# A change to a kernel

A Trainium2 kernel in raw Bass. Each change is traced through the code before it is run; then its result is given, and at the end why.

## The inputs

From the reference program:

~~~python
D_MODEL = 1024
BATCH = 1
SEQ = 256
DEPTH = 2
GRID_W = 64
CTX_LEN = 256
N_MIXERS = 2
N_HEADS = 16
N_KV_HEADS = 4
HEAD_DIM = D_MODEL // N_HEADS
GROUP = N_HEADS // N_KV_HEADS
Q_DIM = N_HEADS * HEAD_DIM
KV_DIM = N_KV_HEADS * HEAD_DIM
WINDOW = 128
BLOCK = 128
ROPE_THETA = 10000.0
ROPE_QUARTER = HEAD_DIM // 4
CONV_WIDTH = 3
D_FF = 2816
N_MOD = 9
RMS_EPS = 1e-6
NEG_INF = -1e30
HALF_STEP = 0.5
DEPTH_2 = 1
HEAD_DIM_2 = 64
ROPE_DIM = HEAD_DIM_2 // 4
ROPE_THETA_2 = 500000.0
NORM_EPS = 1e-6
ATTN_SCALE = HEAD_DIM_2 ** -0.5
NSA_HEADS = 8
NSA_GROUPS = 2
NSA_REP = NSA_HEADS // NSA_GROUPS
CMP_LEN = 32
CMP_STRIDE = 16
CMP_HIDDEN = 256
SEL_BLOCK = 64
SEL_TOPN = 8
WINDOW_2 = 512
WIN_QBLOCK = 128
NSA_QCHUNK = 64
MOBA_HEADS = 8
MOBA_BLOCK = 256
MOBA_TOPK = 3
MOBA_QCHUNK = 16
PAD_MULT = 256
D_FF_2 = ((-(-8 * D_MODEL // 3)) + 255) // 256 * 256
PLE_DIM = 256
IN_COLS = sum(IN_SPLITS)
IN_CUTS = tuple(int(c) for c in np.cumsum(IN_SPLITS)[:-1])
def setup_inputs(seed=0):
    out = dict(first_inputs(seed))
    for name, value in second_inputs(seed + 1).items():
        if name != "x":
            out[name + "_2"] = value
    return out
def setup_inputs(seed=0):
    import zlib
    import numpy as np
    out = dict(_drawn_inputs(seed))
    spreads = {}
    factors = {'attn_sink': 8.0,
     'nsa_q_gain_2': 7.18,
     'nsa_kc_gain_2': 8.0,
     'nsa_ks_gain_2': 8.0,
     'nsa_kw_gain_2': 8.0,
     'nsa_pe_k_2': 8.0,
     'nsa_pe_v_2': 3.951,
     'moba_q_gain_2': 7.178,
     'moba_k_gain_2': 8.0,
     'g_ple_2': 3.98}
    for name, (base, spread) in spreads.items():
        noise = np.random.default_rng([zlib.crc32(name.encode()), seed]).standard_normal(out[name].shape)
        drawn = base * np.exp(spread * noise) if base else spread * noise
        out[name] = __import__('jax').numpy.asarray(drawn.astype(out[name].dtype))
    for name, factor in factors.items():
        out[name] = (out[name] * factor).astype(out[name].dtype)
    return out
~~~

## The kernel

This version passes the check below. Parts that the changes do not touch are left out, as marked.

~~~python
from collections import namedtuple
from contextlib import ExitStack
import concourse.bass as bass
from concourse import mybir
F32 = mybir.dt.float32
F32R = mybir.dt.float32r
I32 = mybir.dt.int32
ALU = mybir.AluOpType
ACT = mybir.ActivationFunctionType
P = 128
D = 1024
NC = D // P
S = 256
# ... lines 14 to 21 left out
UNIT = 2048
# ... lines 23 to 32 left out
COLS = (slice(0, S), slice(S, T2))
BOTH = slice(0, T2)
APART = (6, 7, 7)
Unit = namedtuple("Unit", "phase ul src at elems cols")
def weight_units():
    units, first = [], {}
    def phase(name, ul, elems, src=None, at=0, cols=COLS[X]):
        first[name] = len(units)
        for n in ul:
            units.append(Unit(name, n, src or name, at + n, elems, cols))
    def ffn(f, gu, dn):
        n0, n1 = FFN_HALVES
        if f < 3:
            k = APART[f]
            phase(f"gu{f}ax", range(k), UNIT, gu)
            phase(f"gu{f}az", range(k), UNIT, gu, cols=COLS[Z])
            phase(f"gu{f}a", range(k, n0), UNIT, gu, cols=BOTH)
            phase(f"dn{f}a", range(NC), n0 * P, dn + "a", cols=BOTH)
            phase(f"gu{f}b", range(n1), UNIT, gu, n0, BOTH)
            phase(f"dn{f}bx", range(NC), n1 * P, dn + "b")
            phase(f"dn{f}bz", range(NC), n1 * P, dn + "b", cols=COLS[Z])
        else:
            phase(f"gu{f}a", range(n0), UNIT, gu)
            phase(f"dn{f}a", range(NC), n0 * P, dn + "a")
            phase(f"gu{f}b", range(n1), UNIT, gu, n0)
            phase(f"dn{f}b", range(NC), n1 * P, dn + "b")
    ffn(0, "gu00", "dn00")
    phase("conv_cux", range(NC), UNIT, "conv_cu")
    phase("conv_cuz", range(NC), UNIT, "conv_cu", cols=COLS[Z])
    phase("conv_b", range(NC // 2), UNIT, cols=BOTH)
    phase("conv_outx", range(NC // 2), UNIT, "conv_out")
    phase("conv_outz", range(NC // 2), UNIT, "conv_out", cols=COLS[Z])
    ffn(1, "gu01", "dn01")
    ffn(2, "gu10", "dn10")
    phase("attn_kvx", range(2), UNIT, "attn_kv")
    phase("attn_q", range(NC // 2), UNIT)
    phase("attn_kvz", range(2), UNIT, "attn_kv", cols=COLS[Z])
    phase("attn_o", range(NC // 2), UNIT)
    ffn(3, "gu11", "dn11")
    phase("w_in_a", range(8), UNIT)
    phase("w_in_b", range(2), UNIT)
    phase("w_in_c", range(2), UNIT)
    phase("w_in_d", range(8), UNIT)
    phase("w_up", range(4), UNIT)
    phase("w_out", range(4), UNIT)
    ffn(4, "gu2", "dn2")
    phase("ple_proj", range(1), UNIT)
    phase("ple_gate", range(4), UNIT)
    return units, first
UNITS, FIRST = weight_units()
COUNT = {name: sum(u.phase == name for u in UNITS) for name in FIRST}
def phase_units(*names):
    return [u for name in names for u in range(FIRST[name], FIRST[name] + COUNT[name])]
def numbered(units, start=0):
    return {u: start + n for n, u in enumerate(units)}
MOD_OF, made = {}, N_FIRST
for name, n, part in (("gu0a", 2, slice(None)), ("dn0a", 1, slice(None)), ("gu0b", 2, slice(0, 11)),
                      ("dn0bx", 1, slice(0, 6, 2)), ("conv_b", 2, slice(None)), ("conv_outx", 1, slice(0, 2)),
                      ("gu1a", 2, slice(None)), ("dn1a", 1, slice(None)), ("gu1b", 2, slice(0, 11)),
                      ("dn1bx", 1, slice(0, 6, 2)),
                      ("gu2a", 2, slice(None)), ("dn2a", 1, slice(None)), ("gu2b", 2, slice(0, 11)),
                      ("dn2bx", 1, slice(0, 6, 2))):
    for u in phase_units(name)[part]:
        MOD_OF[u] = range(made, min(made + n, N_MODS))
        made = MOD_OF[u].stop
assert made == N_MODS
def mods_by(u):
    return sum(len(g) for v, g in MOD_OF.items() if v < u)
GU = [f"gu{f}{h}" for f in range(5) for h in "ab"] + [f"gu{f}a{s}" for f in range(3) for s in "xz"]
# ... lines 102 to 111 stand in the diff
    return 2 * i if i < 7 else i + 6
def build(nc, t, out, vec_at):
    pe, dve, act, sp, pool = nc.tensor, nc.vector, nc.scalar, nc.sync, nc.gpsimd
    mem = ExitStack()
    def sb(name, shape, dt=F32, stack=None):
        return (stack or mem).enter_context(nc.sbuf_tensor(name, list(shape), dt))
    def sem(name):
        return nc.alloc_semaphore(name)
    n_vec = t["vecs"].shape[1]
    vecs = sb("vecs", [P, n_vec])
    mats = sb("mats", [P, 4, P])
# ... lines 123 to 130 stand in the diff
    sq = sb("sq", [P, 2, T2])
    ssum = sb("ssum", [P, 2, T2])
    tok = sb("tok", [P, 9])
    stats = sb("stats", [P, 5, 64])
    y = sb("y", [P, NC, T2])
    mod_raw = [sb(f"mod_raw{j}", [P, D]) for j in range(2)]
    mod_sb = sb("mod_sb", [P, N_MODS, 2])
    cond = sb("cond", [P, NC, 32])
    ab = sb("ab", [P, 2, NC, 2])
    ps_g = mem.enter_context(nc.psum_tensor("ps_g", [P, 4, 512], F32))
    ps_s = mem.enter_context(nc.psum_tensor("ps_s", [P, 4, 512], F32))
    ring = [gate_tmp[:, 0, :], gate_tmp[:, 1, :], prod[:, 0, :], prod[:, 1, :]]
    pair_slots = [gate_tmp, prod]
    b1 = ExitStack()
    h1 = [sb(f"h{j}", [P, NC, T2], F32R, b1) for j in range(2)]
    wide = sb("wide", [P, 2, 2, S + 2], F32, b1)
    cond_b = sb("cond_b", [P, 2, D], F32, b1)
    early1 = ExitStack()
    w_first = [y[:].rearrange("p a (b n) -> p (a b) n", n=P).rearrange("p (m k) n -> p m k n", m=4)]
    w_first += [sb(f"w_first{n}", [P, 4, NC, P], F32, early1)[:] for n in range(1, 4)]
    early1.close()
    apart = ExitStack()
    sb("skip0", [P, NC, T2], F32, apart)
    kv_raw = sb("kv_raw", [P, 8 * S], F32, apart)
# ... lines 155 to 160 stand in the diff
    h2 = [sb(f"b2_h{j}", [P, NC, S], F32R, b2) for j in range(2)]
    apart2 = ExitStack()
# ... lines 163 to 174 stand in the diff
    gate_n = sb("gate_n", [P, NC * 24], F32, b2)
    pos_i = sb("pos_i", [P, S], I32, b2)
    early2 = ExitStack()
    to_row = sb("to_row", [P, 4, 32], F32, early2)
    from_row = sb("from_row", [P, NT, P], F32, early2)
    gate_t = sb("gate_t", [24, S], F32, early2)
    hid_t = sb("hid_t", [P, 2, S], F32, early2)
# ... lines 182 to 187 stand in the diff
    v_tok1 = kv_raw[:, 4 * S:8 * S].rearrange("p (a n) -> p a n", a=4)
    yf = y[:].rearrange("p a b -> p (a b)")
    q1 = yf[:, 0:8 * S].rearrange("p (a n) -> p a n", a=8)
    k1 = yf[:, 8 * S:12 * S].rearrange("p (a n) -> p a n", a=2)
    m1 = yf[:, 12 * S:14 * S].rearrange("p (a n) -> p a n", a=2)
    band = mod_raw[0][:].rearrange("p (q n) -> p q n", q=2)
    rope1 = mod_raw[1][:, 0:2 * S].rearrange("p (q n) -> p q n", q=2)
    branch = small[:, 0:48].rearrange("p (q n) -> p q n", q=2)
    hid_c = small[:, 48:168].rearrange("p (k m n) -> p k m n", k=2, m=2)
    kc = small[:, 168:183]
# ... lines 198 to 235 left out
    def stream_of(u):
        return Z if UNITS[u].cols == COLS[Z] else X
# ... lines 238 to 279 left out
    for tile in range(4):
        for qt in range(2):
            n = (qt + 1) * P
            for b in range(3):
                for half in range(2):
# ... lines 285 to 288 left out
                    if b == 0:
                        items2.append(Item(qs, kc[rws, :], 15, causal[:, S + 15 * qt:S + 15 * qt + 15], None, None, wgt,
# ... lines 291 to 318 left out
                          [t_[:, :, n:n + S] for n in (0, S) for t_ in (gate_tmp, sq)],
                          [ps_s[:, 2 + j, :].rearrange("p (a n) -> p a n", a=2) for j in range(2)],
                          [prod[:, :, n:n + S] for n in (0, S)])
    D_UNITS = phase_units("w_in_d")
    STEPS = len(items2) // 2 + 3
    CHUNK0 = NC
    CHUNKS = 2 * NC * (len(D_UNITS) - 1) - CHUNK0
    def step_by(n, chunk):
        return -(-(2 * NC * (n - 1) + chunk - CHUNK0) * STEPS // CHUNKS) + 1
    consts_in = sem("consts_in")
# ... lines 329 to 335 stand in the diff
    raw_in = [sem(f"raw_in{j}") for j in range(2)]
    mod_in = [sem(f"mod_in{j}") for j in range(2)]
    hi_made, lo_made = sem("hi_made"), sem("lo_made")
    half_done, unit_done, evac = sem("half_done"), sem("unit_done"), sem("evac")
    gate_made, half_hi, half_lo = sem("gate_made"), sem("half_hi"), sem("half_lo")
    cond_made = sem("cond_made")
    mod_step, cond_cleared = sem("mod_step"), sem("cond_cleared")
    by_pe, copied_by_pe, first_turned = sem("by_pe"), sem("copied_by_pe"), sem("first_turned")
    first_kept = sem("first_kept")
    first_rows = [ssum[:, Z, :], sq[:, Z, :]]
# ... lines 346 to 360 left out
        sem(n) for n in ("i_scores", "i_top", "i_max", "i_exp", "i_total", "i_sum", "i_normed", "i_turned", "i_copied",
                         "i_out", "i_half", "i_kept", "i_sink"))
    gn_hi, gn_lo = sem("gn_hi"), sem("gn_lo")
    gates_made, rooted, shift_kept, prod_made = (
        sem(n) for n in ("gates_made", "rooted", "shift_kept", "prod_made"))
# ... lines 366 to 369 left out
        sem(n) for n in ("br_logits", "br_rooted", "br_sig", "br_turned", "br_copied", "br_made"))
    r_square, r_summed, r_var, r_std, r_rows, r_spread, r_normed = (
        sem(n) for n in ("r_square", "r_summed", "r_var", "r_std", "r_rows", "r_spread", "r_normed"))
    r_swapped, r_cos, r_sin, r_rotated = (sem(n) for n in ("r_swapped", "r_cos", "r_sin", "r_rotated"))
    c_first, c_hidden, c_turned, c_hid_c, c_second = (
        sem(n) for n in ("c_first", "c_hidden", "c_turned", "c_hid_c", "c_second"))
    kc_copied, vc_copied, kc_squared, kc_summed, kc_var, kc_std, kc_step, kc_swapped, kc_made = (
        sem(n) for n in ("kc_copied", "vc_copied", "kc_squared", "kc_summed", "kc_var", "kc_std", "kc_step",
                         "kc_swapped", "kc_made"))
# ... lines 379 to 381 left out
    def sync_program():
        for dst, src in ((vecs[:], t["vecs"]), (mats[:], t["mats"]), (swap2[:], t["swap2"])):
            sp.dma_start(dst, src).then_inc(consts_in, 16)
        def weights(u):
            unit = UNITS[u]
            if u >= 2:
                sp.wait_ge(lo_made, 2 * (u - 2) + 2)
            sp.dma_start(w_raw[u % 2][:, 0:unit.elems], t[unit.src][unit.at]).then_inc(raw_in[u % 2], 16)
# ... lines 390 to 397 left out
        for u in range(2, len(UNITS)):
# ... lines 399 to 408 left out
    def tensor_program():
# ... lines 410 to 412 left out
                g = 32 * (k % 4)
                mm = pe.matmul(ps_s[g:g + 32, 2 + n % 2, :], cond[:, k, :], w_first[n][:, :, k, :],
                               start=(k < 4), stop=(k >= 4))
            mm.then_inc(by_pe, 1)
        def first_turn(n):
            pe.wait_ge(copied_by_pe, n + 1)
            if n >= 2:
                pe.wait_ge(first_kept, n)
            for m in range(4):
                mm = pe.matmul(ps_g[:, 2 + n % 2, 2 * m:2 * m + 2], first_rows[n % 2][:, m * P:(m + 1) * P],
                               vec("add_groups", 0, 2), start=True, stop=True)
            mm.then_inc(first_turned, 1)
        def first_unit(p):
            w = [w_[0][:].rearrange("p (k n) -> p k n", k=NC) for w_ in (w_hi, w_lo)]
            if p % 2 == 0:
                pe.wait_ge(lo_made, p // 2 + 1)
            pe.wait_ge(n_low[X], p + 1)
            for m in range(2):
                for k in (2 * p, 2 * p + 1):
                    for n, (wp, ap) in enumerate(PARTS):
                        mm = pe.matmul(ps_g[:, m, COLS[X]], w[wp][:, k, m * P:(m + 1) * P], h1[ap][:, k, COLS[X]],
                                       start=(k == 0 and n == 0), stop=(k == NC - 1 and n == 2))
            if p % 2:
                mm.then_inc(unit_done if p == 3 else half_done, 1)
        def first_mods():
            pe.wait_ge(cond_made, 1)
            first_rows_of(0)
# ... lines 440 to 451 left out
        def sums(r, s):
# ... lines 453 to 459 left out
            if r:
                pe.wait_ge(root_made[s], r)
            for n, part in enumerate(summed):
                mm = pe.matmul(mean_of(s), mean, part, start=(n == 0), stop=(n == len(summed) - 1))
            mm.then_inc(sums_done[s], 1)
        def turn_roots():
            pe.wait_ge(root_made[X], sum_in(6) + 1)
            for j in range(2):
                mm = pe.matmul(ps_s[:, Z, j:j + 1], roots[:, j * P:(j + 1) * P], ident[:, 0:1], start=True, stop=True)
            mm.then_inc(tok_turned, 1)
# ... lines 470 to 476 stand in the diff
                if half == 0 and u >= 2:
                    pe.wait_ge(evac, u - 2 if u > FIRST["ple_gate"] else u - 1)
                for m in range(mt):
                    for k in range(half * kc // 2, (half + 1) * kc // 2):
                        if beside is not None:
                            beside((half * mt + m) * kc // 2 + k - half * kc // 2)
                        if ready is not None and m == 0:
                            ready(k)
                        for n, (wp, ap) in enumerate(PARTS):
                            at = own_bank(u)[:, m, :] if one_bank else ps_g[:, 2 * (u % 2) + m, cs]
                            mm = pe.matmul(at, w[wp][:, k, m * P:(m + 1) * P], acts[ap][:, k, cs],
                                           start=(k == 0 and n == 0 and not (one_bank and m)),
# ... lines 489 to 495 stand in the diff
                for k in range(NC):
                    if beside is not None:
                        beside(i * NC + k)
                    for n, (wp, ap) in enumerate(PARTS):
                        mm = pe.matmul(ps_g[:, 2 * (u % 2) + i // 2, S * (i % 2):S * (i % 2) + S],
                                       acts[ap][:, k, i * P:(i + 1) * P], w[wp][:, k, :],
                                       start=(k == 0 and n == 0), stop=(k == NC - 1 and n == 2))
                    if k == NC // 2 - 1 and (i + 1) * P == UNITS[u].cols.stop:
                        mm.then_inc(half_done, 1)
            mm.then_inc(unit_done, 1)
        def feature_phase(name, acts, kc, mt, ready=None, beside=None):
            for n, u in enumerate(phase_units(name)):
                if u == 0:
                    continue
                feature_unit(u, acts, kc, mt, ready if n == 0 else None,
                             None if beside is None else lambda at, n=n: beside(n, at))
        def root_at(i, sums_i):
            def beside(n, at):
                if (n, at) == sums_i:
                    sums(sum_in(i), X)
            return beside
        def norms_at(s, o, i, name):
            sums_o, sums_i = SUMS_AT[name]
            def beside(n, at):
                if (n, at) == sums_o:
                    sums(sum_out(o), s)
                if (n, at) == sums_i:
# ... lines 523 to 549 left out
        def conv():
            feature_phase("conv_cux", h1, NC, 2, normed(1, X), norms_at(Z, 0, 1, "cux"))
            feature_phase("conv_cuz", h1, NC, 2, normed(1, Z))
            feature_phase("conv_b", h1, NC, 2)
            b = HALVED[FIRST["conv_b"]]
# ... lines 555 to 557 left out
        def rotate1(rr, evacuated, src):
# ... lines 559 to 561 left out
            pe.matmul(rotated(rr), swap1, src, start=True, stop=True).then_inc(rot_turned, 1)
# ... lines 563 to 606 left out
        def attn_layer():
# ... lines 608 to 611 left out
            feature_unit(kx, h1, NC, 2, normed(4, X), lambda at: norms(0, at))
            token_unit(vx, h1, lambda at: norms(1, at))
            feature_unit(q[0], h1, NC, 2, None, lambda at: norms(2, at))
            rotate1(0, kx + 1, k_raw[:, :, 0:S])
            feature_unit(q[1], h1, NC, 2, None, lambda at: norms(3, at))
            feature_unit(q[2], h1, NC, 2, None, lambda at: norms(4, at))
# ... lines 618 to 620 left out
            feature_unit(kz, h1, NC, 2, normed(4, Z),
                         lambda at: rotate1(3, q[2] + 1, q_raw[:, 4:6, :]) if at == NC else None)
# ... lines 623 to 630 left out
        def branch_matmuls():
            pe.wait_ge(gn_lo, 1)
            for k in range(NC):
                for n, (wp, ap) in enumerate(PARTS):
                    mm = pe.matmul(ps_s[0:24, 2, 0:S], gn[wp][:, k * 24:(k + 1) * 24], h2[ap][:, k, :],
                                   start=(k == 0 and n == 0), stop=(k == NC - 1 and n == 2))
            mm.then_inc(br_logits, 1)
        def branch_turn():
            pe.wait_ge(br_sig, 1)
            for qt in range(2):
                mm = pe.transpose(ps_s[:, 3, qt * 24:(qt + 1) * 24], gate_t[:, qt * P:(qt + 1) * P], ident[0:24, 0:24])
            mm.then_inc(br_turned, 1)
        def sum_rows(pairs):
            for pair in pairs:
                pe.wait_ge(r_square, pair + 1)
                for j in (2 * pair, 2 * pair + 1):
                    g = 32 * (j % 4)
                    mm = pe.matmul(ps_s[g:g + 32, 0, 0:S], to_row[:, j // 4, :],
                                   ring[pair % 4][:, S * (j % 2):S * (j % 2) + S],
                                   start=(j < 4), stop=(j + 4 >= NT))
            mm.then_inc(r_summed, 1)
        def compress(kv):
            pe.wait_ge(flat_made, 8 * (kv + 1) + 1)
            pe.wait_ge(cw1_in, 16 * 5)
            if not kv:
                pe.wait_ge(tok_kept, 1)
# ... lines 657 to 664 left out
        def spread_rows(pairs, normed_before):
# ... lines 666 to 668 left out
            for n, pair in enumerate(pairs):
# ... lines 670 to 673 left out
        def swap(pairs, n0, normed_before, sines_before):
# ... lines 675 to 677 left out
            for n, pair in enumerate(pairs):
# ... lines 679 to 702 left out
        def kc_swap():
            pe.wait_ge(kc_step, 2)
            pe.matmul(ps_s[:, 1, KC], swap2[:], kc, start=True, stop=True).then_inc(kc_swapped, 1)
        def projections():
            root = root_at(6, (1, 0))
            a, b, c = phase_units("w_in_a"), phase_units("w_in_b"), phase_units("w_in_c")
            for u in a[:4]:
                feature_unit(u, h2, NC, 2, normed(6, X) if u == a[0] else None, lambda at, n=UNITS[u].ul: root(n, at))
# ... lines 711 to 737 left out
            step = attention(att2)
            def attend(chunk):
                if chunk == 0:
                    pe.wait_ge(kc_made, 1)
                    pe.wait_ge(r_rotated, 7)
                    pe.wait_ge(br_made, 1)
                if chunk >= 0:
                    for n in range(chunk * STEPS // CHUNKS, (chunk + 1) * STEPS // CHUNKS):
                        step(n)
            for n, u in enumerate(D_UNITS[1:]):
# ... lines 748 to 754 stand in the diff
                        pe.wait_ge(i_kept, NC + 4 * src + 4)
                    if src == 0:
                        pe.wait_ge(evac, u if u == FIRST["w_up"] else u - 1)
                    for m in range(2):
                        for k in range(4):
                            for n, (wp, ap) in enumerate(PARTS):
                                mm = pe.matmul(ps_g[:, 2 * (u % 2) + m, src * S:(src + 1) * S],
                                               w[wp][:, 4 * src + k, m * P:(m + 1) * P], hid2[ap][:, 4 * src + k, :],
                                               start=(k == 0 and n == 0), stop=(k == 3 and n == 2))
# ... lines 764 to 770 stand in the diff
                for m in (2 * pair, 2 * pair + 1):
                    for k in range(2):
                        for n, (wp, ap) in enumerate(PARTS):
                            mm = pe.matmul(proj[pair][:, S * (m % 2):S * (m % 2) + S], w[wp][:, k, m * P:(m + 1) * P],
                                           p_r[ap][:, k, :], start=(k == 0 and n == 0), stop=(k == 1 and n == 2))
                if pair == 2:
                    mm.then_inc(half_done, 1)
            mm.then_inc(unit_done, 1)
            root = root_at(8, (0, 2))
            for u in phase_units("ple_gate"):
                feature_unit(u, h2, NC, 2, normed(8, X) if UNITS[u].ul == 0 else None,
                             lambda at, n=UNITS[u].ul: root(n, at), one_bank=True)
# ... lines 783 to 796 left out
    def vector_program():
# ... lines 798 to 820 left out
            in_low(0, X, h1, 0)
            in_mult(0, X, 2)
            in_low(0, X, h1, 1)
            in_mult(0, X, 3)
            first_part(2)
            in_low(0, X, h1, 2)
            first_part(3)
            in_low(0, X, h1, 3)
        def low_half(u, n):
            if u < len(UNITS):
# ... lines 831 to 837 stand in the diff
            low_half(u, 1)
        def low_ahead(u):
            low_half(u + 3, 0)
        def low_put_off(u):
            if grows(u + 2):
                low_ahead(u - 1)
            low_half(u + 2, 1)
            low_ahead(u)
        def mod_product_x(g):
            n = g - N_FIRST
# ... lines 848 to 934 left out
        def turn_of(u, hid=None, keep_off=False, ahead=None):
            ph, ul = UNITS[u].phase, UNITS[u].ul
            cs = UNITS[u].cols
            s = stream_of(u)
            j = u % 2
            if ph[:3] in ("gu3", "gu4"):
                dve.wait_ge(unit_done, u + 1)
# ... lines 942 to 967 left out
            elif ph == "conv_b":
                dve.wait_ge(unit_done, u + 1)
# ... lines 970 to 972 left out
            elif ph == "dn4a" or ph[:2] == "dn" and ph[3] == "b":
                d = x[:, ul, cs] if ph[2] == "4" else y[:, ul, cs]
                dve.wait_ge(unit_done, u + 1)
# ... lines 976 to 978 left out
            elif ph == "w_out":
                d = x[:, 2 * ul:2 * ul + 2, 0:S]
                dve.wait_ge(unit_done, u + 1)
                dve.tensor_tensor(d, d, ps_g[:, 2 * j:2 * j + 2, 0:S], ALU.add).then_inc(evac, 1)
            elif ph in ("w_in_a", "w_in_d") or ph == "w_in_b" and ul == 0:
                dst = {"w_in_a": qk, "w_in_b": qk[:, 16:18, :], "w_in_d": gates}[ph]
                dve.wait_ge(unit_done, u + 1)
                if ph == "w_in_d" and ul == 0:
                    dve.wait_ge(evac, u)
                dve.tensor_tensor(dst[:, 2 * ul:2 * ul + 2, :],
# ... lines 989 to 1002 left out
            elif ph[:7] == "conv_cu":
                for n, tap in enumerate((0, 2)):
# ... lines 1005 to 1010 left out
            elif ph == "conv_b":
# ... lines 1012 to 1027 left out
        def turns(us, hid=None, last_off=False):
            for u in us:
                late = last_off and u == us[-1]
                turn_of(u, hid, late)
                if not (late or last_off and u == us[-2] and grows(u + 3)):
                    low_ahead(u)
# ... lines 1034 to 1041 left out
        def rotate1(rr, src, dst):
# ... lines 1043 to 1047 left out
            dve.tensor_tensor(dst, src, cos, ALU.mult).then_inc(rot_step, 1)
            dve.tensor_tensor(m1, rotated(rr), sin, ALU.mult).then_inc(rot_step, 1)
            dve.wait_ge(rot_step, 2 * rr + 2)
            dve.tensor_tensor(dst, dst, m1, ALU.add).then_inc(rot_made, 1)
# ... lines 1052 to 1109 left out
        def attn_layer():
            us = phase_units("attn_kvx", "attn_q")
            for n, (u, code) in enumerate(zip(us, BESIDE_DVE["kvq"], strict=True)):
# ... lines 1113 to 1136 left out
            turns(phase_units("attn_o"), last_off=True)
# ... lines 1138 to 1168 left out
        def normalise_rows(pairs):
            for n, pair in enumerate(pairs):
# ... lines 1171 to 1175 left out
        def rotate2(pairs, n0):
            for n, pair in enumerate(pairs):
                dve.wait_ge(r_swapped, pair + 1)
                if pair >= 4:
                    dve.wait_ge(r_rotated, pair - 3)
                dve.tensor_tensor(ring[pair % 4].rearrange("p (a n) -> p a n", a=2),
                                  ps_s[:, BANKS[n0 + n], :].rearrange("p (a n) -> p a n", a=2),
                                  rope2[:, 1:2, :].to_broadcast([P, 2, S]), ALU.mult).then_inc(r_sin, 1)
            for n, pair in enumerate(pairs):
                two = qk[:, 2 * pair:2 * pair + 2, :]
                dve.wait_ge(r_cos, pair + 1)
                dve.wait_ge(r_sin, pair + 1)
                dve.tensor_tensor(two, two, ring[pair % 4].rearrange("p (a n) -> p a n", a=2),
                                  ALU.add).then_inc(r_rotated, 1)
# ... lines 1190 to 1202 stand in the diff
            dve.tensor_tensor(gate_t[:], ps_s[0:24, 2, 0:S], roots[0:24], ALU.mult).then_inc(br_rooted, 1)
            dve.wait_ge(tok_turned, 1)
            dve.tensor_copy(tok[:, 0:2], ps_s[:, Z, 0:2]).then_inc(tok_kept, 1)
            angles(1, 0.0, 0.0)
            turns(a[5:7])
            comp = branch.rearrange("p q (h b) -> p q h b", b=3)
            dve.wait_ge(br_copied, 1)
            dve.tensor_scalar(comp[:, 0, :, 0], comp[:, 0, :, 0], vec("any_block"), None,
                              ALU.mult).then_inc(br_made, 1)
            turn_of(a[7])
# ... lines 1213 to 1239 left out
            dve.scalar_tensor_tensor(kc, kc, vec("kc_gain"), kc_tmp, ALU.mult, ALU.mult).then_inc(kc_step, 1)
# ... lines 1241 to 1246 left out
            dve.tensor_tensor(kc, kc, rope2[:, 0, ends], ALU.mult).then_inc(kc_step, 1)
            dve.wait_ge(kc_step, 4)
            dve.tensor_tensor(kc, kc, kc_tmp, ALU.add).then_inc(kc_made, 1)
            rotate2((5, 6), 0)
            low_ahead(D_UNITS[0])
        def beside_gates(step_):
            for n, u in enumerate(D_UNITS):
# ... lines 1254 to 1260 left out
        def up_phase():
            for u in phase_units("w_up"):
                j, ul = u % 2, UNITS[u].ul
                pa, pb = (prod[:, n, :].rearrange("p (m n) -> p m n", m=2) for n in range(2))
                dve.wait_ge(unit_done, u + 1)
# ... lines 1266 to 1282 left out
        def ple():
# ... lines 1284 to 1286 left out
            turns(phase_units("ple_proj"))
            for u in phase_units("ple_gate"):
                ul = UNITS[u].ul
                two = slice(2 * ul, 2 * ul + 2)
                dve.wait_ge(unit_done, u + 1)
# ... lines 1292 to 1304 left out
        def ffn_units(f, hid, last_off=False):
            turns(phase_units(*[n for n in (f"gu{f}az", f"gu{f}a", f"dn{f}a", f"gu{f}b", f"dn{f}bx", f"dn{f}b")
# ... lines 1307 to 1320 left out
        turns(phase_units("conv_cuz"))
        dve.wait_ge(conv_step, 2 * len(CONV))
        turns(phase_units("conv_b"), hid1)
        turns(phase_units("conv_outx"))
# ... lines 1325 to 1352 left out
        turns(D_UNITS[-1:])
        up_phase()
        turns(phase_units("w_out"), last_off=True)
        low_put_off(last_of("w_out"))
        keep_roots(7)
        split_p()
        ffn_units(4, hid2, last_off=True)
        ple()
    def scalar_program():
        def high_half(u, n):
            if u < len(UNITS):
                half = UNITS[u].elems // 2
                cols = slice(n * half, (n + 1) * half)
# ... lines 1366 to 1373 stand in the diff
        def high_ahead(u):
            high_half(u + 3, 0)
        def high_put_off(u):
            if grows(u + 2):
                high_ahead(u - 1)
            high_half(u + 2, 1)
            high_ahead(u)
        def squares(r, s, p, src):
            if p == 0 and r:
                act.wait_ge(sums_done[s], r)
# ... lines 1384 to 1388 left out
            act.activation(into, src[:, 2 * p:2 * p + 2, COLS[s]], ACT.Square).then_inc(sq_made[s], 1)
        def first_mods():
# ... lines 1391 to 1402 left out
            def rows_copied(n):
# ... lines 1404 to 1406 left out
                act.activation(first_rows[n % 2], ps_s[:, 2 + n % 2, :], ACT.Copy).then_inc(copied_by_pe, 1)
# ... lines 1408 to 1420 left out
        def scaled(o, s, p):
# ... lines 1422 to 1425 left out
            for a in range(2):
                ins = act.activation(slot(p, s)[:, a, :], y[:, 2 * p + a, COLS[s]], ACT.Copy,
# ... lines 1428 to 1432 left out
        def taken_in(i, s, h, p):
# ... lines 1434 to 1445 left out
            act.activation(h[0][:, 2 * p:2 * p + 2, COLS[s]], slot(p, s), ACT.Copy).then_inc(n_high[s], 1)
        def unrooted_high(i, p):
            for c in (2 * p, 2 * p + 1):
                ins = act.activation(UNROOTED[i][0][:, c, 0:S], x[:, c, 0:S], ACT.Copy, scale=unrooted_scale(i, c))
# ... lines 1450 to 1464 left out
        def back_and_in(o, i):
            sqrt_ready()
            if i == 5:
                layer, k, n = IN[5]
                act.activation(h1[0][:, :, shift_cols], mod_at(layer, k)[:, :, 0:1].to_broadcast([P, NC, 2]),
                               ACT.Copy).then_inc(shift_hi, 1)
# ... lines 1471 to 1486 left out
        def turn_of(u, hid=None, keep_off=False, ahead=None):
            ph, ul = UNITS[u].phase, UNITS[u].ul
            cs = UNITS[u].cols
# ... lines 1490 to 1498 left out
            elif ph[:2] == "gu" or ph[:7] == "conv_cu":
                act.wait_ge(unit_done, u + 1)
                if u >= 2:
                    act.wait_ge(evac, u - 1)
                act.activation(gate_tmp[:, j, cs], ps_g[:, 2 * j, cs],
                               ACT.Silu if ph[:2] == "gu" else ACT.Copy).then_inc(gate_made, 1)
            elif ph[:2] == "dn" and ph[3] == "a" and ph != "dn4a":
                act.wait_ge(unit_done, u + 1)
                act.activation(y[:, ul, cs], ps_g[:, 2 * j, cs], ACT.Copy).then_inc(evac, 1)
            elif ph[:8] == "conv_out" or ph == "attn_o":
                act.wait_ge(unit_done, u + 1)
                act.activation(y[:, 2 * ul:2 * ul + 2, cs], ps_g[:, 2 * j:2 * j + 2, cs],
                               ACT.Copy).then_inc(evac, 1)
            elif ph[:7] == "attn_kv":
                act.wait_ge(unit_done, u + 1)
                if ul == 0:
                    act.activation(k_raw[:, :, cs], ps_g[:, 2 * j:2 * j + 2, cs], ACT.Copy).then_inc(evac, 1)
                else:
                    act.activation(v_tok1[:, 2 * s:2 * s + 2, :], ps_g[:, 2 * j + s, :].rearrange("p (a n) -> p a n", a=2),
                                   ACT.Copy).then_inc(evac, 1)
# ... lines 1519 to 1522 left out
            elif ph == "attn_q":
                act.wait_ge(unit_done, u + 1)
                act.activation(q_raw[:, 2 * ul:2 * ul + 2, :], ps_g[:, 2 * j:2 * j + 2, 0:S],
                               ACT.Copy).then_inc(evac, 1)
            elif ph == "w_in_b" and ul or ph == "w_in_c":
                c = 0 if ph == "w_in_b" else S + ul * S
                act.wait_ge(tok_kept, 1)
                act.wait_ge(unit_done, u + 1)
                act.wait_ge(evac, u)
                for i in range(2):
                    ins = act.activation(v_tok2[:, i, c:c + S], ps_g[:, 2 * j, S * i:S * i + S], ACT.Copy,
# ... lines 1534 to 1547 left out
            if ph[:2] == "gu":
# ... lines 1549 to 1552 left out
                act.activation(hid[0][:, ul, cs], prod[:, j, cs], ACT.Copy).then_inc(half_hi, 1)
            elif ph[:7] == "conv_cu":
                act.wait_ge(evac, u + 1)
                act.activation(y[:, ul, cs], wide[:, j, s, 1:S + 1], ACT.Copy,
                               scale=vec("conv_w", NC + ul)).then_inc(conv_mid, 1)
            elif ph == "conv_b":
                act.wait_ge(evac, u + 1)
                act.activation(hid[0][:, 2 * ul:2 * ul + 2, :], prod[:], ACT.Copy).then_inc(half_hi, 1)
# ... lines 1561 to 1567 left out
        def turns(us, hid=None, last_off=False):
            for u in us:
                late = last_off and u == us[-1]
                turn_of(u, hid, late)
                if not (late or last_off and u == us[-2] and grows(u + 3)):
                    high_ahead(u)
# ... lines 1574 to 1580 left out
        def attention(a, behind=None):
# ... lines 1582 to 1594 left out
            def copy_turned(t_):
# ... lines 1596 to 1600 left out
                act.activation(a.probs[t_ % 2][0:w, :, 0:m], a.turned[t_ % len(a.turned)][0:w, :, 0:m],
                               ACT.Copy).then_inc(i_copied, 1)
            def keep_high(t_):
                it = a.items[2 * t_ + 1]
                if it.close:
                    act.wait_ge(i_out, a.b + t_ + 1)
                    act.activation(a.hid[0][:, it.tile, 0:S], ps_s[:, a.closed[2 * t_ + 1] % 2, 0:S],
                                   ACT.Copy).then_inc(i_half, 1)
# ... lines 1609 to 1614 left out
                    keep_high(t_ - 4)
                if behind is not None:
                    behind(t_)
        def attn_layer():
            act.wait_ge(mod_step, 2 * mods_by(FIRST["attn_kvx"]))
            act.dma_start(band, t["band"]).then_inc(band_in, 16)
            act.dma_start(rope1, t["rope1"]).then_inc(rope1_in, 16)
            window(phase_units("attn_kvx", "attn_q"), BESIDE_ACT["kvq"], 3, 4, Z)
            kz, vz = phase_units("attn_kvz")
            turn_of(kz)
            high_ahead(kz)
            turn_of(vz, keep_off=True)
            attention(att1)
# ... lines 1628 to 1634 stand in the diff
                (to_row[:], t["to_row"]),
# ... lines 1636 to 1643 stand in the diff
                (mod_raw[0][:], t["cw1"][1][:, 0:1024]),
                (mod_raw[1][:], t["cw1"][1][:, 1024:2048]),
                (y[:, 0:4, :].rearrange("p a b -> p (a b)"), t["cw1"][2]),
                (y[:, 4:8, :].rearrange("p a b -> p (a b)"), t["cw1"][3]),
            ]
            for dst, src in loads[a:b]:
                act.dma_start(dst, src).then_inc(cw1_in, 16)
        def row_squares(pairs):
            for pair in pairs:
                act.wait_ge(evac, FIRST["w_in_a"] + pair + 1)
                if pair >= 4:
                    act.wait_ge(r_summed, 1)
# ... lines 1656 to 1680 stand in the diff
            act.activation(gate_t[:], gate_t[:], ACT.Sigmoid).then_inc(br_sig, 1)
            turn_of(a[5])
            high_ahead(a[5])
            row_squares((4, 5))
            turn_of(a[6])
            act.wait_ge(br_turned, 1)
            act.activation(branch, ps_s[:, 3, 0:48].rearrange("p (q n) -> p q n", q=2),
                           ACT.Copy).then_inc(br_copied, 1)
            high_ahead(a[6])
            row_squares((6,))
# ... lines 1691 to 1699 left out
            act.activation(hid_t[:, 0, :], ps_s[:, 1, 0:S], ACT.Copy).then_inc(c_hidden, 1)
# ... lines 1701 to 1703 left out
            act.activation(hid_t[:, 1, :], ps_s[:, 1, 0:S], ACT.Copy).then_inc(c_hidden, 1)
# ... lines 1705 to 1711 left out
            act.activation(kc, ps_s[:, 1, KC], ACT.Copy).then_inc(kc_copied, 1)
            act.activation(v_cmp, ps_s[0:15, 1, S:S + 2 * HD], ACT.Copy).then_inc(vc_copied, 1)
            act.wait_ge(kc_copied, 1)
            act.activation(kc_tmp, kc, ACT.Square).then_inc(kc_squared, 1)
# ... lines 1716 to 1720 left out
        def beside_gates(step_):
            for n, u in enumerate(D_UNITS):
# ... lines 1723 to 1731 left out
        def up_phase():
            for u in phase_units("w_up"):
                ul = UNITS[u].ul
# ... lines 1735 to 1738 left out
                act.activation(h2[0][:, 2 * ul:2 * ul + 2, :], merged, ACT.Copy).then_inc(merge_hi, 1)
# ... lines 1740 to 1742 left out
        def ffn_units(f, hid, last_off=False):
            turns(phase_units(*[n for n in (f"gu{f}az", f"gu{f}a", f"dn{f}a", f"gu{f}b", f"dn{f}bx", f"dn{f}b")
# ... lines 1745 to 1757 left out
        turns(phase_units("conv_cuz"))
        turns(phase_units("conv_b"), hid1)
        turns(phase_units("conv_outx"))
        window(phase_units("conv_outz"), BESIDE_ACT["outz"], 1, 2, X)
        window(phase_units("gu1ax"), BESIDE_ACT["gux"], 1, 2, Z, hid1)
        ffn_units(1, hid1)
        window(phase_units("dn1bz"), BESIDE_ACT["dnz"], 2, 3, X)
        window(phase_units("gu2ax"), BESIDE_ACT["gux"], 2, 3, Z, hid1)
        ffn_units(2, hid1)
        window(phase_units("dn2bz"), BESIDE_ACT["dnz"], 3, 4, X)
        attn_layer()
# ... lines 1769 to 1774 stand in the diff
        projections()
        attention(att2, beside_gates)
        turn_of(D_UNITS[-1])
        act.wait_ge(evac, D_UNITS[-1] + 1)
        sigmoids(0)
        high_ahead(D_UNITS[-1])
        act.dma_start(p_in, t["p"]).then_inc(p_there, 16)
        up_phase()
        turns(phase_units("w_out"), last_off=True)
        high_put_off(last_of("w_out"))
        root(sum_in(7), X)
        act.wait_ge(p_there, 16)
        act.activation(p_r[0][:], p_in, ACT.Copy).then_inc(p_hi, 1)
# ... lines 1788 to 1790 left out
        turns(phase_units("ple_proj", "ple_gate"))
    def pool_program():
# ... lines 1793 to 1802 left out
        def window(codes, o, s, per_pair):
# ... lines 1804 to 1807 left out
            for n, code in enumerate(codes):
# ... lines 1809 to 1837 left out
    b2.close()
    mem.close()
def _units(w, kc, cols):
    import numpy as np
    K, N = w.shape
    assert K == kc * P and N % cols == 0
    return np.ascontiguousarray(w.reshape(kc, P, N // cols, cols).transpose(2, 1, 0, 3)
                                .reshape(N // cols, P, kc * cols))
# ... lines 1846 to 1853 left out
def layout(i):
    import numpy as np
    f32 = np.float32
    t, cols, vec_at = {}, [], {}
    def add(name, a):
        vec_at[name] = sum(c.shape[1] for c in cols)
        cols.append(np.asarray(a, f32).reshape(P, -1))
# ... lines 1861 to 1884 left out
    t["vecs"] = np.ascontiguousarray(np.concatenate(cols, axis=1))
# ... lines 1886 to 1931 left out
    t["conv_b"] = _units(cw[:, :D], NC, 2 * P)
# ... lines 1933 to 1953 left out
    t["gate_n"] = _units(g_n, NC, 24)[0]
# ... lines 1955 to 1976 left out
~~~

## The check

Each version is built for the chip and then run in the instruction-level simulator with its race detector on. The run must end, and the outputs must be finite and agree with the reference within bounds. A version can fail by a data race, a semaphore race, a deadlock, NaN or inf, wrong values, a read of memory that it has not written, or a refusal by the build. The simulator fills memory that was never written with NaN and refuses most reads of bytes that still belong to an earlier tile.

## Change 1, to the kernel above

~~~diff
--- before.py
+++ after.py
@@ -102,10 +102,17 @@
 GATED = numbered(sorted(phase_units("conv_cux", "conv_cuz", *GU)))
 HALVED = numbered(sorted(phase_units("conv_b", *GU)))
 CONV = numbered(phase_units("conv_cux", "conv_cuz"))
+def weight_slot(u):
+    return 0 if UNITS[u].cols == BOTH and UNITS[u].phase != "conv_b" else 80
+HI_STARTS, LO_STARTS = (0, 80), (48, 0)
+def weight_at(u, starts):
+    return (weight_slot(u) - starts[u % 2]) % P
 def halves_by(tile, *names):
     return max(HALVED[u] + 1 for u in phase_units(*[n for n in names if n in FIRST]) if UNITS[u].ul == tile)
 def grows(u):
     return UNITS[u].elems > UNITS[u - 2].elems or UNITS[u - 2].phase == "ple_proj"
+def moves_up(u):
+    return any(weight_at(u, starts) > weight_at(u - 2, starts) for starts in (HI_STARTS, LO_STARTS))
 def sum_out(o):
     return 2 * o + 1
 def sum_in(i):
@@ -123,8 +130,9 @@
     swap2 = sb("swap2", [P, P])
     ident, mean, head_ones, swap1 = (mats[:, j, :] for j in range(4))
     w_raw = [sb(f"w_raw{j}", [P, UNIT]) for j in range(2)]
-    w_hi = [sb(f"w_hi{j}", [P, UNIT], F32R) for j in range(2)]
-    w_lo = [sb(f"w_lo{j}", [P, UNIT], F32R) for j in range(2)]
+    w_hi = [sb(f"w_hi{j}", [P, UNIT + (80, 96)[j]], F32R) for j in range(2)]
+    w_lo = [sb(f"w_lo{j}", [P, UNIT + 80], F32R) for j in range(2)]
+    sb("fill0", [P, 32])
     x = sb("x", [P, NC, T2])
     gate_tmp = sb("gate_tmp", [P, 2, T2])
     prod = sb("prod", [P, 2, T2])
@@ -155,6 +163,7 @@
     sb("skip1", [P, NC, T2], F32, apart)
     q_raw = sb("q_raw", [P, NC, S], F32, apart)
     apart.close()
+    sb("fill1", [P, 120], F32, b1)
     hid1 = [sb(f"hid{j}", [P, HID, T2], F32R, b1) for j in range(2)]
     b1.close()
     b2 = ExitStack()
@@ -163,12 +172,12 @@
     qk = sb("qk", [P, 18, S], F32, apart2)
     apart2.close()
     h3 = [sb(f"b2_h3_{j}", [P, NC, S], F32R, b2) for j in range(2)]
-    sb("skip2", [P, 2, S], F32, b2)
     gates = sb("gates", [P, 2 * NC, S], F32, b2)
     v_tok2 = sb("v_tok", [P, 2, 3 * S], F32, b2)
     flat = sb("flat", [P, 2, 16, 32], F32, b2)
     rope2 = sb("rope2", [P, 2, S], F32, b2)
     causal = sb("causal", [P, S + 30], F32, b2)
+    sb("fill2", [P, 96], F32, b2)
     p_r = [sb(f"p_r{j}", [P, 2, S], F32R, b2) for j in range(2)]
     gn = [a[:].rearrange("p a n -> p (a n)")[:, 0:NC * 24] for a in p_r]
     small = sb("small", [P, 320], F32, b2)
@@ -182,6 +191,12 @@
     rows = sb("rows", [P, S], F32, early2)
     early2.close()
     hid2 = [sb(f"b2_hid{j}", [P, HID, S], F32R, b2) for j in range(2)]
+    def hi_of(u):
+        at = weight_at(u, HI_STARTS)
+        return w_hi[u % 2][:, at:at + UNIT]
+    def lo_of(u):
+        at = weight_at(u, LO_STARTS)
+        return w_lo[u % 2][:, at:at + UNIT]
     b_mod = vecs[:, vec_at["b_mod"]:vec_at["b_mod"] + 2 * N_MODS].rearrange("p (m s) -> p m s", s=2)
     dump = ps_s[:, 2:4, :].rearrange("p a n -> p (a n)")
     k_raw = kv_raw[:, 0:4 * S].rearrange("p (a n) -> p a n", a=2)
@@ -329,7 +344,7 @@
     x_in, ctx_in = sem("x_in"), sem("ctx_in")
     band_in, rope1_in = sem("band_in"), sem("rope1_in")
     p_there = sem("p_there")
-    tables_in, cw1_in = sem("tables_in"), sem("cw1_in")
+    gate_in, tables_in, cw1_in = sem("gate_in"), sem("tables_in"), sem("cw1_in")
     stored = sem("stored")
     cond_in = sem("cond_in")
     first_in = [sem(f"first_in{j}") for j in range(4)]
@@ -470,7 +485,7 @@
         def normed(i, s):
             return lambda k: pe.wait_ge(n_low[s], 4 * i + k // 2 + 1)
         def feature_unit(u, acts, kc, mt, ready=None, beside=None, one_bank=False):
-            w = [w_[u % 2][:, 0:kc * mt * P].rearrange("p (k n) -> p k n", k=kc) for w_ in (w_hi, w_lo)]
+            w = [w_[:, 0:kc * mt * P].rearrange("p (k n) -> p k n", k=kc) for w_ in (hi_of(u), lo_of(u))]
             cs = SHIFTED if UNITS[u].phase[:3] == "gu3" else UNITS[u].cols
             for half in range(2):
                 pe.wait_ge(lo_made, 2 * u + half + 1)
@@ -489,7 +504,7 @@
                                            stop=(k == kc - 1 and n == 2 and (m == mt - 1 or not one_bank)))
                 mm.then_inc(half_done if half == 0 else unit_done, 1)
         def token_unit(u, acts, beside=None):
-            w = [w_[u % 2][:].rearrange("p (k n) -> p k n", k=NC) for w_ in (w_hi, w_lo)]
+            w = [w_.rearrange("p (k n) -> p k n", k=NC) for w_ in (hi_of(u), lo_of(u))]
             pe.wait_ge(lo_made, 2 * u + 2)
             pe.wait_ge(evac, u - 1)
             for i in range(UNITS[u].cols.start // P, UNITS[u].cols.stop // P):
@@ -748,7 +763,7 @@
                 feature_unit(u, h2, NC, 2, None, lambda at, n=n: attend(2 * NC * n + at - CHUNK0), one_bank=True)
         def up_phase():
             for u in phase_units("w_up"):
-                w = [w_[u % 2][:].rearrange("p (k n) -> p k n", k=NC) for w_ in (w_hi, w_lo)]
+                w = [w_.rearrange("p (k n) -> p k n", k=NC) for w_ in (hi_of(u), lo_of(u))]
                 for src in range(2):
                     pe.wait_ge(lo_made, 2 * u + src + 1)
                     if u == FIRST["w_up"]:
@@ -764,7 +779,7 @@
                     mm.then_inc(half_done if src == 0 else unit_done, 1)
         def ple():
             u = FIRST["ple_proj"]
-            w = [w_[u % 2][:].rearrange("p (k n) -> p k n", k=2) for w_ in (w_hi, w_lo)]
+            w = [w_.rearrange("p (k n) -> p k n", k=2) for w_ in (hi_of(u), lo_of(u))]
             pe.wait_ge(p_lo, 1)
             pe.wait_ge(lo_made, 2 * u + 2)
             for pair in range(NC // 2):
@@ -831,7 +846,7 @@
                 half = UNITS[u].elems // 2
                 cols = slice(n * half, (n + 1) * half)
                 dve.wait_ge(hi_made, 2 * u + n + 1)
-                dve.tensor_tensor(w_lo[u % 2][:, cols], w_raw[u % 2][:, cols], w_hi[u % 2][:, cols].bitcast(F32),
+                dve.tensor_tensor(lo_of(u)[:, cols], w_raw[u % 2][:, cols], hi_of(u)[:, cols].bitcast(F32),
                                   ALU.subtract).then_inc(lo_made, 1)
         def low_split(u):
             low_half(u, 0)
@@ -1190,13 +1205,13 @@
         def projections():
             keep_roots(6)
             a, b, c = phase_units("w_in_a"), phase_units("w_in_b"), phase_units("w_in_c")
-            turns(a[:3])
-            dve.wait_ge(tables_in, 16 * 5)
+            turns(a[:2])
+            dve.wait_ge(gate_in, 16 * 2)
             dve.wait_ge(gn_hi, 1)
             dve.tensor_tensor(gn[1], gate_n[:], gn[0].bitcast(F32), ALU.subtract).then_inc(gn_lo, 1)
             step(dve.tensor_copy(pos_f, pos_i[:]))
             step(dve.tensor_scalar(ang, pos_f, vec("inv_freq"), None, ALU.mult))
-            turns(a[3:4])
+            turns(a[2:4])
             angles(0, 0.25, 1.5707963267948966)
             turns(a[4:5])
             dve.wait_ge(br_logits, 1)
@@ -1366,8 +1381,8 @@
                 if n == 0:
                     act.wait_ge(raw_in[u % 2], 16 * (u // 2 + 1))
                 if u >= 2:
-                    act.wait_ge(half_done if n == 0 and not grows(u) else unit_done, u - 1)
-                act.activation(w_hi[u % 2][:, cols], w_raw[u % 2][:, cols], ACT.Copy).then_inc(hi_made, 1)
+                    act.wait_ge(unit_done if n or grows(u) or moves_up(u) else half_done, u - 1)
+                act.activation(hi_of(u)[:, cols], w_raw[u % 2][:, cols], ACT.Copy).then_inc(hi_made, 1)
         def high_split(u):
             high_half(u, 0)
             high_half(u, 1)
@@ -1628,7 +1643,7 @@
             high_put_off(vz)
             act.wait_ge(i_kept, NC)
             turns(phase_units("attn_o"), last_off=True)
-        def load_tables(a, b):
+        def load_tables():
             loads = [
                 (gate_n[:], t["gate_n"]),
                 (pos_i[:], t["positions"].partition_broadcast(P)),
@@ -1636,8 +1651,8 @@
                 (from_row[:], t["from_row"]),
                 (causal[:], t["causal"]),
             ]
-            for dst, src in loads[a:b]:
-                act.dma_start(dst, src).then_inc(tables_in, 16)
+            for n, (dst, src) in enumerate(loads):
+                act.dma_start(dst, src).then_inc(gate_in if n < 2 else tables_in, 16)
         def load_compression(a, b):
             loads = [
                 (x[:, :, S:T2], t["cw1"][0].rearrange("p (k n) -> p k n", k=8)),
@@ -1656,25 +1671,23 @@
                 act.activation(ring[pair % 4].rearrange("p (a n) -> p a n", a=2), qk[:, 2 * pair:2 * pair + 2, :],
                                ACT.Square).then_inc(r_square, 1)
         def projections():
+            load_tables()
             root(sum_in(6), X)
             a, b, c = phase_units("w_in_a"), phase_units("w_in_b"), phase_units("w_in_c")
             turn_of(a[0])
-            load_tables(0, 3)
             high_ahead(a[0])
             turn_of(a[1])
-            load_tables(3, 5)
+            act.wait_ge(gate_in, 16 * 2)
+            act.activation(gn[0], gate_n[:], ACT.Copy).then_inc(gn_hi, 1)
             high_ahead(a[1])
             turn_of(a[2])
             high_ahead(a[2])
-            act.wait_ge(tables_in, 16 * 5)
-            act.activation(gn[0], gate_n[:], ACT.Copy).then_inc(gn_hi, 1)
-            load_compression(0, 2)
+            load_compression(3, 4)
             turn_of(a[3])
-            load_compression(2, 4)
+            load_compression(4, 5)
             row_squares((0, 1))
             high_ahead(a[3])
             turn_of(a[4])
-            load_compression(4, 5)
             row_squares((2, 3))
             high_ahead(a[4])
             act.wait_ge(br_rooted, 1)
@@ -1769,6 +1782,7 @@
         back_and_in(4, 5)
         high_put_off(last_of("attn_o"))
         root(sum_in(5), X)
+        load_compression(0, 3)
         ffn_units(3, hid1, last_off=True)
         back_and_in(5, 6)
         high_put_off(last_of("dn3b"))
~~~

### Trace

1. The diff in order, without judgement.
 - Module level: new `weight_slot`, `HI_STARTS`, `LO_STARTS`, `weight_at` and `moves_up`.
 - Buffers: `w_hi[0]` becomes 2128 columns, `w_hi[1]` 2144, both `w_lo` 2128. `fill0` is added.
 - `fill1` is added in `b1`. `skip2` goes and `fill2` comes in `b2`.
 - `hi_of(u)` and `lo_of(u)` give a 2048-column window at a shifted start.
 - Semaphore `gate_in` is added beside `tables_in`.
 - PE views in `feature_unit`, `token_unit`, `up_phase` and `ple` use the windows.
 - DVE: `low_half` uses the windows; `projections` waits `gate_in` at 32 in place of `tables_in` at 80, after two units rather than three.
 - ACT: `high_half` uses the windows and a new choice of wait; `load_tables` runs whole at the start of `projections`; `load_compression` pieces move, with (0, 3) ahead of `ffn_units(3, ...)`.

2. The starts by hand. `(weight_slot(u) - starts[u % 2]) % P` gives these values.
 - High, even u: slot 0 gives 0, slot 80 gives 80.
 - High, odd u: slot 0 gives (0-80)%128 = 48, slot 80 gives 0.
 - Low, even u: slot 0 gives 80, slot 80 gives 32.
 - Low, odd u: slot 0 gives 0, slot 80 gives 80.
 The largest ends are 80+2048 = 2128 in `w_hi[0]`, 48+2048 = 2096 of 2144 in `w_hi[1]`, and 2128 in each `w_lo`. No window runs out of bounds.

3. Are shifted halves still protected when a buffer is reused? `high_half(u, 0)` waits for `half_done` only if the unit neither grows nor moves up in either buffer. When the start is equal or lower, equal-size first halves end at or before the previous unit's second half. The second half (`n` = 1) always waits `unit_done`. DVE's `low_half` waits `hi_made`, which follows that wait. For readers that use the same window, this closes with `act.wait_ge(unit_done if n or grows(u) or moves_up(u) else half_done, u - 1)`.

4. Do all readers use the same window? The readers of `w_hi` and `w_lo` printed are `first_unit`, `feature_unit`, `token_unit`, `up_phase` and `ple`. The diff edits four of them. `first_unit` is printed whole and no hunk reaches it. The line offset is +15 both at the semaphore hunk and at the `feature_unit` hunk, so nothing between them changed. It keeps `w = [w_[0][:].rearrange("p (k n) -> p k n", k=NC) for w_ in (w_hi, w_lo)]`.

5. Does that view still build? `w_hi[0]` and `w_lo[0]` have 2128 columns, and 2128 / 8 = 266 exactly. The rearrange is accepted with n = 266, and `[:, k, m * P:(m + 1) * P]` stays within 266. The build sees a legal operand, with the row stride changed from 256 to 266 and the start at column 0.

6. Where does unit 0 lie? Unit 0 is `gu0ax`, ul 0, `cols=COLS[X]`, so `weight_slot(0)` = 80. The high part starts at 80 and the low part at 32. ACT writes `w_hi[0][:, 80:1104]` and then `1104:2128`. DVE writes `w_lo[0][:, 32:1056]` and then `1056:2080`.

7. `first_unit` run by hand. At p = 0 it waits `lo_made` 1 and `n_low[X]` 1. The first matmul, m = 0 and k = 0, takes its stationary operand from column 0 to 127 of a part. Columns 0 to 79 of `w_hi[0]` and 0 to 31 of `w_lo[0]` are before the data.
 - k = 1 reads from 266 where the data of k = 1 begin at 80+256 = 336.
 - p = 2, k = 4 reads from 1064; the data begin at 1104.
 - p = 3, k = 7, m = 1 reads 1990 to 2117. In `w_lo[0]` columns 2080 to 2117 lie past the data.
 Every k reads the wrong columns as well.

8. Could some earlier writer have filled columns 0 to 79? `w_hi` and `w_lo` come from `mem`, ahead of every closed stack, so no alias overlays them. An even unit starts at 0 in `w_hi[0]` only with `cols == BOTH`, and the first such phase is `gu0a`, after `gu0ax` and `gu0az`. Those are written through `high_half` in unit order. No printed line fills them before unit 0, and the diff adds none. The simulator therefore holds NaN there.

9. Is `first_unit` really used for unit 0? `feature_phase` says `if u == 0: continue`, and `first_unit` raises `half_done` at p = 1 and `unit_done` at p = 3, the signals every later unit counts on. Unit 0 goes through it. The NaN enters the contraction of `ps_g[:, 0, COLS[X]]` with the first matmuls. The finding is certain on every schedule.

10. A second consequence. `high_half(2, 0)` has the same slot and start, so it waits only `half_done` 1, met after p = 1, and writes `w_hi[0][:, 80:1104]`. At p = 2, k = 4, `first_unit` reads 1064 to 1319. Columns 1064 to 1103 overlap. Whether something else on ACT orders it stands in left-out lines. It can only come after the reads of step 7.

11. The tables. `gate_in` gets two increments of 16, and both waits ask for 32. `tables_in` now gets 48 from three loads; its later waits stand in left-out lines if anywhere. Early `load_compression(0, 3)` writes the Z half of `x` and both `mod_raw`; `band` and `rope1` were read in the attention layer before it, though the closing waits of `back_and_in` are left out. All of this is far later than unit 0.

12. Space. The base grows by (80+96+80+80+32)*4 = 1472 bytes. `fill1` adds 480 bytes in `b1`, and `b2` loses 2048 and gains 384. The width of `vecs` is left out, so no total can be formed. New matmul operands are SBUF slices at 4-byte starts, which fits the Trainium skill's SBUF page on element alignment.

13. Weighing. The windows, the reuse waits and the gate semaphore close on printed lines. `first_unit` was left on the old layout and reads columns of `w_hi[0]` and `w_lo[0]` that nothing has written, with its first matmuls. That is met before the possible race of step 10, and before any comparison of values. The forecast is a read of never-written memory, visible as NaN entering PSUM.

Verdict before the run: it reads memory that it has not written, or goes out of bounds (chance of passing: 3 in 100).

### Result

The version read memory that it had not written, or went out of bounds.

~~~text
RuntimeError: Attempt to read data for sbuf tensor w_hi0 (id: 11) accessed memory that's partially uninitialized
~~~

## Trying a fix

Steps 4 to 8 found it: `w_hi0` in the message is `w_hi[0]`, where `first_unit` reads from column 0 though unit 0 starts at 80. It needs both windows. `tables_in` likewise lost its printed wait; `sum_rows` should wait for 48 before reading `to_row`.

~~~diff
--- before.py
+++ after.py
@@ -439,5 +439,5 @@
             mm.then_inc(first_turned, 1)
         def first_unit(p):
-            w = [w_[0][:].rearrange("p (k n) -> p k n", k=NC) for w_ in (w_hi, w_lo)]
+            w = [w_.rearrange("p (k n) -> p k n", k=NC) for w_ in (hi_of(0), lo_of(0))]
             if p % 2 == 0:
                 pe.wait_ge(lo_made, p // 2 + 1)
@@ -657,4 +657,5 @@
             mm.then_inc(br_turned, 1)
         def sum_rows(pairs):
+            pe.wait_ge(tables_in, 16 * 3)
             for pair in pairs:
                 pe.wait_ge(r_square, pair + 1)
~~~

Unit 0 is now read at 80 and 32 with row stride 256, and the first half ends at 1104, so the wait of unit 2 on `half_done` also fits. The three loads raise `tables_in` to exactly 48 and are issued before the squares that `sum_rows` needs, so the added wait cannot block. A left-out wait for 80, or a left-out reader on the old layout, remains the main risk; the shifted halves and earlier loads look ordered. Chance of passing: 77 in 100.

The patched version passed the check.

The run confirms that with both windows in `first_unit` the check passes, on the simulator only, not run on a chip. The patch cures the fault and gives up no part of the change. The cause says `tables_in` "lost its printed wait"; two were printed, one on DVE and one on ACT, each for `16 * 5`. The new wait in `sum_rows` was not tested alone, and its need rests partly on left-out lines.

## Why change 1 failed

The rule is the check's refusal of reads of unwritten memory: an ordinary matmul may read only columns that have been written, and here that means columns of the window its writers used. Before the change the buffers held exactly `UNIT` columns and the unit began at 0, so the whole-buffer view was right.

A chip would be harmed too: by the code's arithmetic every k multiplies wrong columns. Not run on a chip.

The trace in hindsight. The deciding steps are 4 to 8; their numbers recount correctly. Step 4's list of printed readers is short by one: DVE's `low_half` also reads `w_hi`, but the diff moves it to `hi_of(u)`, so the finding stands.

Step 9, "The NaN enters the contraction", and step 13, "visible as NaN entering PSUM", are false for this run: the simulator refused the read of `w_hi0` itself.

Step 10's overlap, 1064 to 1103, is absent from the patched version, where k = 4 starts at 1104; whether it raced is not run.

Step 11 left `tables_in` to left-out lines. Yet `sum_rows`, printed, reads `to_row` with only an `r_square` wait of its own, and the change turned DVE's and ACT's waits for 80 into waits on `gate_in`. The patched version adds `pe.wait_ge(tables_in, 16 * 3)`; a race without it is likely, not run.

To carry over. When a change shifts where data lie inside a buffer or changes its length, list every view of that buffer, special first-unit paths included. A whole-buffer rearrange can still divide evenly, as 2128 by 8 does, and build with a wrong stride.
